# Moving the copy of the spread expert indices out of PSUM (`spread_choice`) from the vector engine to the scalar engine

A Trainium2 kernel in raw Bass, reviewed for correctness before it was run.

## The reference

~~~python
import math
import jax
import jax.numpy as jnp
from jax import lax
import numpy as np
D_MODEL = 1024
BATCH = 1
SEQ = 1024
DEPTH = 1
DEC_BATCH = 1
DEC_SEQ = 32
PAST_LEN = 2048
CHUNK = 64
N_META = 16
D_LRU = 512
LRU_BLOCKS = 8
LRU_BLOCK = D_LRU // LRU_BLOCKS
CONV_W = 4
LRU_C = 8.0
MLSTM_HEADS = 4
MLSTM_HEAD_DIM = 128
D_MLSTM = MLSTM_HEADS * MLSTM_HEAD_DIM
D_MIX = D_LRU + D_MLSTM
D_IN = 2 * D_LRU + 4 * D_MLSTM + 2 * MLSTM_HEADS
PEER_HEADS = 8
PEER_KEYS = 128
PEER_EXPERTS = PEER_KEYS * PEER_KEYS
PEER_QDIM = 256
PEER_HALF = PEER_QDIM // 2
PEER_TOPK = 16
PEER_BLOCK = 128
EPS = 1e-6
kernel_name = 'hymba_rglru_mlstm_peer_stream_step'
def rmsnorm(x, g):
    xf = x.astype(jnp.float32)
    y = xf * lax.rsqrt(jnp.mean(xf * xf, axis=-1, keepdims=True) + EPS)
    return (y * g.astype(jnp.float32)).astype(x.dtype)
def causal_conv(xl, hist, w, b):
    T = xl.shape[1]
    full = jnp.concatenate([hist.astype(xl.dtype), xl], axis=1)
    out = full[:, 0:T] * w[0]
    for j in range(1, CONV_W):
        out = out + full[:, j:j + T] * w[j]
    return out + b, full[:, -(CONV_W - 1):]
def rglru(xc, wa, ba, wx, bx, lam, h0, reset_first):
    B, T, _ = xc.shape
    xb = xc.reshape(B, T, LRU_BLOCKS, LRU_BLOCK)
    r = jax.nn.sigmoid(jnp.einsum('btni,nij->btnj', xb, wa).reshape(B, T, D_LRU).astype(jnp.float32) + ba.astype(jnp.float32))
    i = jax.nn.sigmoid(jnp.einsum('btni,nij->btnj', xb, wx).reshape(B, T, D_LRU).astype(jnp.float32) + bx.astype(jnp.float32))
    log_a = -LRU_C * r * jax.nn.softplus(-lam.astype(jnp.float32))
    a = jnp.exp(log_a)
    mult = jnp.sqrt(-jnp.expm1(2.0 * log_a))
    if reset_first:
        mult = mult.at[:, 0].set(1.0)
    bt = mult * i * xc.astype(jnp.float32)
    bt = bt.at[:, 0].add(a[:, 0] * h0)
    def comb(left, right):
        al, bl = left
        ar, br = right
        return al * ar, ar * bl + br
    _, h = lax.associative_scan(comb, (a, bt), axis=1)
    return h, h[:, -1]
def mlstm_chunk(carry, q, k, v, ig, lf):
    c_prev, n_prev, m_prev = carry
    L = q.shape[1]
    b = jnp.cumsum(lf, axis=1)
    causal = jnp.tril(jnp.ones((L, L), dtype=bool))[None, :, :, None]
    d = b[:, :, None, :] - b[:, None, :, :] + ig[:, None, :, :]
    d = jnp.where(causal, d, -jnp.inf)
    inter = b + m_prev[:, None, :]
    m_tok = jnp.maximum(inter, jnp.max(d, axis=2))
    w = jnp.exp(d - m_tok[:, :, None, :])
    s = jnp.einsum('blhd,bshd->blsh', q, k) * w
    decay = jnp.exp(inter - m_tok)
    num = decay[..., None] * jnp.einsum('blhd,bhde->blhe', q, c_prev) + jnp.einsum('blsh,bshe->blhe', s, v)
    den = decay * jnp.einsum('blhd,bhd->blh', q, n_prev) + jnp.sum(s, axis=2)
    h = num / jnp.maximum(jnp.abs(den), jnp.exp(-m_tok))[..., None]
    m_new = m_tok[:, -1]
    dec_prev = jnp.exp(b[:, -1] + m_prev - m_new)
    w_end = jnp.exp(b[:, -1:, :] - b + ig - m_new[:, None, :])
    c_new = dec_prev[..., None, None] * c_prev + jnp.einsum('bsh,bshd,bshe->bhde', w_end, k, v)
    n_new = dec_prev[..., None] * n_prev + jnp.einsum('bsh,bshd->bhd', w_end, k)
    return (c_new, n_new, m_new), h
def mlstm_run(carry, q, k, v, ig, lf, lead):
    B = q.shape[0]
    outs = []
    if lead > 0:
        carry, h_lead = mlstm_chunk(carry, q[:, :lead], k[:, :lead], v[:, :lead], ig[:, :lead], lf[:, :lead])
        outs.append(h_lead)
        q, k, v, ig, lf = q[:, lead:], k[:, lead:], v[:, lead:], ig[:, lead:], lf[:, lead:]
    T = q.shape[1]
    if T <= CHUNK:
        carry, h = mlstm_chunk(carry, q, k, v, ig, lf)
    else:
        n_chunks = T // CHUNK
        def to_chunks(t):
            return jnp.moveaxis(t.reshape((B, n_chunks, CHUNK) + t.shape[2:]), 1, 0)
        def step(c, xs):
            return mlstm_chunk(c, *xs)
        carry, h = lax.scan(step, carry, (to_chunks(q), to_chunks(k), to_chunks(v), to_chunks(ig), to_chunks(lf)))
        h = jnp.moveaxis(h, 0, 1).reshape((B, T) + h.shape[3:])
    outs.append(h)
    return carry, jnp.concatenate(outs, axis=1)
def mixer(xn, conv_hist, h0, c0, n0, m0, w_in, b_gates, conv_w, conv_b, lru_wa, lru_ba, lru_wx, lru_bx,
          lru_lambda, mlstm_norm, w_out, reset_first, lead):
    B, T, _ = xn.shape
    f32 = jnp.float32
    proj = xn @ w_in
    cuts = [D_LRU, 2 * D_LRU, 2 * D_LRU + D_MLSTM, 2 * D_LRU + 2 * D_MLSTM,
            2 * D_LRU + 3 * D_MLSTM, 2 * D_LRU + 4 * D_MLSTM]
    xl, gl, q, k, v, o, gates = jnp.split(proj, cuts, axis=-1)
    xc, conv_new = causal_conv(xl, conv_hist, conv_w, conv_b)
    h_lru, h_last = rglru(xc, lru_wa, lru_ba, lru_wx, lru_bx, lru_lambda, h0.astype(f32), reset_first)
    y_lru = h_lru * jax.nn.gelu(gl.astype(f32))
    hd = (B, T, MLSTM_HEADS, MLSTM_HEAD_DIM)
    qf = q.reshape(hd).astype(f32)
    kf = k.reshape(hd).astype(f32) * (MLSTM_HEAD_DIM ** -0.5)
    vf = v.reshape(hd).astype(f32)
    g = gates.astype(f32) + b_gates.astype(f32)
    ig = g[..., :MLSTM_HEADS]
    lf = jax.nn.log_sigmoid(g[..., MLSTM_HEADS:])
    carry0 = (c0.astype(f32), n0.astype(f32), m0.astype(f32))
    (c1, n1, m1), hm = mlstm_run(carry0, qf, kf, vf, ig, lf, lead)
    hm = hm * lax.rsqrt(jnp.mean(hm * hm, axis=-1, keepdims=True) + EPS)
    y_m = hm.reshape(B, T, D_MLSTM) * mlstm_norm.astype(f32) * jax.nn.sigmoid(o.astype(f32))
    y = jnp.concatenate([y_lru, y_m], axis=-1).astype(xn.dtype) @ w_out
    return y, (conv_new, h_last, c1, n1, m1)
def peer(xn, wq, keys1, keys2, u_tab, v_tab):
    B, T, D = xn.shape
    flat = xn.reshape(B * T, D)
    n_tok = B * T
    n_blk = -(-n_tok // PEER_BLOCK)
    flat = jnp.pad(flat, ((0, n_blk * PEER_BLOCK - n_tok), (0, 0))).reshape(n_blk, PEER_BLOCK, D)
    def block(xb):
        qh = (xb @ wq).reshape(PEER_BLOCK, PEER_HEADS, 2, PEER_HALF)
        s1 = jnp.einsum('thd,nd->thn', qh[:, :, 0], keys1).astype(jnp.float32)
        s2 = jnp.einsum('thd,nd->thn', qh[:, :, 1], keys2).astype(jnp.float32)
        v1, i1 = lax.top_k(s1, PEER_TOPK)
        v2, i2 = lax.top_k(s2, PEER_TOPK)
        cand = (v1[..., :, None] + v2[..., None, :]).reshape(PEER_BLOCK, PEER_HEADS, PEER_TOPK * PEER_TOPK)
        sc, ci = lax.top_k(cand, PEER_TOPK)
        e = (jnp.take_along_axis(i1, ci // PEER_TOPK, axis=-1) * PEER_KEYS
             + jnp.take_along_axis(i2, ci % PEER_TOPK, axis=-1))
        gate = jax.nn.softmax(sc, axis=-1)
        act = jax.nn.gelu(jnp.einsum('td,thkd->thk', xb, u_tab[e]).astype(jnp.float32)) * gate
        return jnp.einsum('thk,thkd->td', act.astype(xb.dtype), v_tab[e])
    out = lax.map(block, flat).reshape(n_blk * PEER_BLOCK, D)[:n_tok]
    return out.reshape(B, T, D)
def setup_inputs(seed: int = 0) -> dict:
    key = jax.random.key(seed)
    ks = jax.random.split(key, 32)
    f32 = jnp.float32
    def nrm(k, shape, scale):
        return jax.random.normal(k, shape, f32) * scale
    u = jax.random.uniform(ks[0], (DEPTH, D_LRU), f32, 0.9, 0.999)
    s = u ** (1.0 / LRU_C)
    lru_lambda = jnp.log(s) - jnp.log1p(-s)
    b_i = nrm(ks[1], (DEPTH, MLSTM_HEADS), 0.1)
    b_f = jnp.linspace(3.0, 6.0, MLSTM_HEADS, dtype=f32)[None, :] + nrm(ks[2], (DEPTH, MLSTM_HEADS), 0.1)
    return {
        'x_prompt': nrm(ks[3], (BATCH, SEQ, D_MODEL), 1.0),
        'x_sample': nrm(ks[4], (DEC_BATCH, DEC_SEQ, D_MODEL), 1.0),
        'state_conv': nrm(ks[5], (DEPTH, DEC_BATCH, CONV_W - 1, D_LRU), 1.0),
        'state_lru': nrm(ks[6], (DEPTH, DEC_BATCH, D_LRU), 0.5),
        'state_mlstm_c': nrm(ks[7], (DEPTH, DEC_BATCH, MLSTM_HEADS, MLSTM_HEAD_DIM, MLSTM_HEAD_DIM), 0.1),
        'state_mlstm_n': nrm(ks[8], (DEPTH, DEC_BATCH, MLSTM_HEADS, MLSTM_HEAD_DIM), 0.5),
        'state_mlstm_m': nrm(ks[9], (DEPTH, DEC_BATCH, MLSTM_HEADS), 1.0),
        'meta_tokens': nrm(ks[10], (N_META, D_MODEL), 1.0),
        'w_in': nrm(ks[11], (DEPTH, D_MODEL, D_IN), D_MODEL ** -0.5),
        'b_gates': jnp.concatenate([b_i, b_f], axis=-1),
        'conv_w': nrm(ks[12], (DEPTH, CONV_W, D_LRU), CONV_W ** -0.5),
        'conv_b': nrm(ks[13], (DEPTH, D_LRU), 0.02),
        'lru_wa': nrm(ks[14], (DEPTH, LRU_BLOCKS, LRU_BLOCK, LRU_BLOCK), LRU_BLOCK ** -0.5),
        'lru_ba': nrm(ks[15], (DEPTH, D_LRU), 0.02),
        'lru_wx': nrm(ks[16], (DEPTH, LRU_BLOCKS, LRU_BLOCK, LRU_BLOCK), LRU_BLOCK ** -0.5),
        'lru_bx': nrm(ks[17], (DEPTH, D_LRU), 0.02),
        'lru_lambda': lru_lambda,
        'mlstm_norm': 1.0 + nrm(ks[18], (DEPTH, D_MLSTM), 0.01),
        'w_out': nrm(ks[19], (DEPTH, D_MIX, D_MODEL), D_MIX ** -0.5),
        'norm_mix': 1.0 + nrm(ks[20], (DEPTH, D_MODEL), 0.01),
        'norm_ffn': 1.0 + nrm(ks[21], (DEPTH, D_MODEL), 0.01),
        'peer_wq': nrm(ks[22], (DEPTH, D_MODEL, PEER_HEADS * PEER_QDIM), D_MODEL ** -0.5),
        'peer_keys1': nrm(ks[23], (DEPTH, PEER_KEYS, PEER_HALF), PEER_HALF ** -0.5),
        'peer_keys2': nrm(ks[24], (DEPTH, PEER_KEYS, PEER_HALF), PEER_HALF ** -0.5),
        'peer_u': nrm(ks[25], (DEPTH, PEER_EXPERTS, D_MODEL), D_MODEL ** -0.5),
        'peer_v': nrm(ks[26], (DEPTH, PEER_EXPERTS, D_MODEL), PEER_HEADS ** -0.5),
        'norm_final': 1.0 + nrm(ks[27], (D_MODEL,), 0.01),
    }
def reference(x_prompt, x_sample, state_conv, state_lru, state_mlstm_c, state_mlstm_n, state_mlstm_m,
              meta_tokens, w_in, b_gates, conv_w, conv_b, lru_wa, lru_ba, lru_wx, lru_bx, lru_lambda,
              mlstm_norm, w_out, norm_mix, norm_ffn, peer_wq, peer_keys1, peer_keys2, peer_u, peer_v,
              norm_final):
    f32 = jnp.float32
    B = x_prompt.shape[0]
    meta = jnp.broadcast_to(meta_tokens[None].astype(x_prompt.dtype), (B, N_META, D_MODEL))
    hp = jnp.concatenate([meta, x_prompt], axis=1)
    hs = x_sample
    zero_conv = jnp.zeros((B, CONV_W - 1, D_LRU), x_prompt.dtype)
    zero_h = jnp.zeros((B, D_LRU), f32)
    zero_c = jnp.zeros((B, MLSTM_HEADS, MLSTM_HEAD_DIM, MLSTM_HEAD_DIM), f32)
    zero_n = jnp.zeros((B, MLSTM_HEADS, MLSTM_HEAD_DIM), f32)
    zero_m = jnp.zeros((B, MLSTM_HEADS), f32)
    p_states = []
    s_states = []
    for l in range(DEPTH):
        lw = (w_in[l], b_gates[l], conv_w[l], conv_b[l], lru_wa[l], lru_ba[l], lru_wx[l], lru_bx[l],
              lru_lambda[l], mlstm_norm[l], w_out[l])
        pw = (peer_wq[l], peer_keys1[l], peer_keys2[l], peer_u[l], peer_v[l])
        yp, stp = mixer(rmsnorm(hp, norm_mix[l]), zero_conv, zero_h, zero_c, zero_n, zero_m, *lw,
                        reset_first=True, lead=N_META)
        hp = hp + yp
        hp = hp + peer(rmsnorm(hp, norm_ffn[l]), *pw)
        ys, sts = mixer(rmsnorm(hs, norm_mix[l]), state_conv[l], state_lru[l], state_mlstm_c[l],
                        state_mlstm_n[l], state_mlstm_m[l], *lw, reset_first=False, lead=0)
        hs = hs + ys
        hs = hs + peer(rmsnorm(hs, norm_ffn[l]), *pw)
        p_states.append(stp)
        s_states.append(sts)
    y_prompt = rmsnorm(hp[:, N_META:], norm_final)
    y_sample = rmsnorm(hs, norm_final)
    conv_p = jnp.stack([st[0] for st in p_states])
    lru_p = jnp.stack([st[1] for st in p_states])
    c_p = jnp.stack([st[2] for st in p_states])
    n_p = jnp.stack([st[3] for st in p_states])
    m_p = jnp.stack([st[4] for st in p_states])
    conv_s = jnp.stack([st[0] for st in s_states])
    lru_s = jnp.stack([st[1] for st in s_states])
    c_s = jnp.stack([st[2] for st in s_states])
    n_s = jnp.stack([st[3] for st in s_states])
    m_s = jnp.stack([st[4] for st in s_states])
    return (y_prompt, y_sample, conv_p, lru_p, c_p, n_p, m_p, conv_s, lru_s, c_s, n_s, m_s)
_drawn_inputs = setup_inputs
def setup_inputs(seed=0):
    import zlib
    import numpy as np
    out = dict(_drawn_inputs(seed))
    spreads = {}
    factors = {'lru_ba': 8.0,
     'lru_bx': 6.818,
     'mlstm_norm': 27.238,
     'norm_mix': 3.183,
     'norm_ffn': 15.016,
     'norm_final': 38.593,
     'state_mlstm_n': 8.0,
     'state_mlstm_m': 5.001}
    for name, (base, spread) in spreads.items():
        noise = np.random.default_rng([zlib.crc32(name.encode()), seed]).standard_normal(out[name].shape)
        drawn = base * np.exp(spread * noise) if base else spread * noise
        out[name] = jnp.asarray(drawn.astype(out[name].dtype))
    for name, factor in factors.items():
        out[name] = (out[name] * factor).astype(out[name].dtype)
    return out
~~~

## The kernel before

This version passed the check below.

Parts that the change does not touch are left out, as marked.

~~~python
import numpy as np
import concourse.bass as bass
from concourse import mybir
from contextlib import ExitStack
D_MODEL = 1024
SEQ = 1024
SAMPLE = 32
META = 16
D_LRU = 512
HEADS = 4
HEAD = 128
CONV_W = 4
D_IN = 2 * D_LRU + 4 * HEADS * HEAD + 2 * HEADS
PEER_HEADS = 8
TOPK = 16
P = 128
CM = D_MODEL // P
FT = D_LRU // P
BLOCKS = SEQ // P
EPS = 1e-6
GELU_CUBIC = 0.044715
GELU_SCALE = -2.0 * (2.0 / np.pi) ** 0.5
COPIES = P // SAMPLE
RING = 10
SETS = 8
LAG = TOPK + 2
GROUPS = P // SAMPLE
QUERY_SLOTS = 5
VECS = 5 * FT + CM
MASKED = -1.0e30
HEAD_TICKS = TOPK
BLOCK_TICKS = PEER_HEADS * HEAD_TICKS
COPY_LAG = 2
QUERY_TICKS = 7
T_PICK = 10
T_NORM, T_XT, T_XT_OUT = 30, 35, 36
T_RESIDUAL = LAG + GROUPS
PARTS = (0, 2, 4, 5)
WIDE_PARTS = (0, 2, 3, 5)
OUT_PARTS = WIDE_PARTS + tuple(7 + t for t in WIDE_PARTS)
T_XL, T_GATES, T_GL, T_Q, T_K, T_V, T_O = 37, 43, 45, 52, 59, 66, 73
T_CONV = 44
T_ROWS = 46
T_GELU = 51
T_LRU = 55
T_CHUNK = 74
T_OUT = 91
T_NORM2 = 105
T_QUERY0 = 110
T_MIXER = T_NORM
T_SAMPLE_Q = 30
MIXER_PACE = 5
MIXER_LEAD = 3
# ... lines 54 to 59 left out
def program(nc, x_prompt, x_sample, meta, w_in, vecs, conv_w, b_gates, lru_wa, lru_wx, w_out, ffn_row, final_row,
            wq, keys, peer_u, peer_v, conv0, lru0, c0, m0, y_prompt, y_sample, conv_out, lru_out, c_out, m_out):
    fp32, u32 = mybir.dt.float32, mybir.dt.uint32
    ALU, ACT, AX = mybir.AluOpType, mybir.ActivationFunctionType, mybir.AxisListType
    ctx = ExitStack()
    with ctx:
        def sb(name, shape, dt=fp32):
            return ctx.enter_context(nc.sbuf_tensor(name, shape, dt))
        def sem(name):
            return ctx.enter_context(nc.semaphore(name))
# ... lines 70 to 105 left out
        G = sb("G", [P, FT, P])
# ... lines 107 to 111 left out
        C = sb("C", [P, HEADS, HEAD + 1])
# ... lines 113 to 145 left out
        BOTH = SAMPLE + META
        def wq_s(ft):
            return ring[:, ft % QUERY_SLOTS, :].rearrange("p (c t) -> p c t", c=CM)
        acc = ctx.enter_context(nc.psum_tensor("acc", [P, D_MODEL], fp32))
        xcur = ctx.enter_context(nc.psum_tensor("xcur", [P, D_MODEL], fp32))
        bank = [ctx.enter_context(nc.psum_tensor(f"bank{b}", [P, 512], fp32)) for b in range(4)]
# ... lines 152 to 217 left out
        LEAD = 2 * SAMPLE + LAG
# ... lines 219 to 240 left out
        def spread_bank(tick):
            return bD if 64 <= tick < 72 else bC if 80 <= tick < 104 else bB
        def spread_of(b):
            return b[:, 0:GROUPS * TOPK].rearrange("p (g j) -> p g j", g=GROUPS)
        def query_start(head):
            return T_QUERY0 + QUERY_TICKS * head
        def spread_tick(head):
            return query_start(head) + T_PICK - BLOCK_TICKS
        def rows_count(name):
# ... lines 250 to 332 left out
        def _(pool):
# ... lines 334 to 352 left out
            U, V = 0, 1
            def gathers(order, held):
# ... lines 355 to 357 left out
                for which, b, e in order:
                    if which == U and e % TOPK == 0:
                        pool.wait_ge(s_sel, heads_before(b) + e // TOPK + 1)
                    if which == V and b is not None and e % TOPK == 0:
                        pool.wait_ge(s_idxv, b * PEER_HEADS + e // TOPK + 1)
                    slot, _ = row_of(which, b, e)
                    old = last.get(slot)
# ... lines 365 to 390 left out
        def _(pe):
# ... lines 392 to 412 left out
            def mixer(v, w, n, full, tick, b=None):
# ... lines 414 to 437 left out
                if tick == T_GATES:
                    pe.wait_ge(s_win[6], 16)
                    if b is not None:
                        pe.wait_ge(s_idxv, b * PEER_HEADS + PEER_HEADS)
                        pe.wait_ge(s_coefv, b * PEER_HEADS + 2)
                    if n == P:
# ... lines 444 to 615 left out
            def query_sample(tick):
                ft = tick - T_SAMPLE_Q
                if 0 <= ft < 2 * PEER_HEADS:
                    if ft == 0:
                        pe.wait_ge(s_x2, 1)
                    pe.wait_ge(s_wq_s[ft % QUERY_SLOTS], ft // QUERY_SLOTS * 16 + 16)
                    group, at = divmod(ft, 2 * COPIES)
                    q, half = divmod(at, 2)
                    out = acc[SAMPLE * q:SAMPLE * q + SAMPLE, 512 * group + P * half:512 * group + P * half + P]
# ... lines 625 to 646 left out
            def add_residual(b, tick):
                g = tick - T_RESIDUAL
                if not 0 <= g < GROUPS:
                    return
                if g == 0:
                    pe.wait_ge(s_h2, streams_before(b) + 1)
                for half in range(2):
                    lo = SAMPLE * ((g + GROUPS // 2 * half) % GROUPS)
                    last = mm(acc[lo:lo + SAMPLE, 512 * half:512 * half + 512], ident[:, SAMPLE * g:SAMPLE * g + SAMPLE],
                              h[:, 512 * half:512 * half + 512], start=False, stop=False)
                if g == GROUPS - 1:
                    last.then_inc(s_acc0, 1)
            def spread_rows(out, values, done):
                for g in range(GROUPS):
                    last = mm(spread_of(out)[:, g, :], takes[:, g, :], values)
                last.then_inc(done, 1)
            def spread_choice(b, head):
                if is_count(b, 0) and head == 0:
                    pe.wait_ge(s_takes, 1)
                pe.wait_ge(s_sel, heads_before(b) + head + 1)
                at = spread_tick(head)
                if at >= 2:
                    copied = b * PEER_HEADS + (at - 2) // TOPK
                else:
                    copied = (b - 1) * PEER_HEADS + (min(at, 0) + BLOCK_TICKS - 2) // TOPK
                if copied > 0:
                    pe.wait_ge(s_coefv, copied)
                spread_rows(bB, ef[:, :], s_idx_ps)
            def spread_coef(b, g, tick, more):
                pe.wait_ge(s_coef, heads_before(b) + g + 1)
                if spread_bank(tick) is bB:
                    at = TOPK * g + TOPK + 1
                    seen = sum(1 for head in range(PEER_HEADS) if spread_tick(head) <= at)
                    if b < BLOCKS - 1:
                        seen += sum(1 for head in range(PEER_HEADS) if spread_tick(head) + BLOCK_TICKS <= at)
                    pe.wait_ge(s_idxv, b * PEER_HEADS + seen)
                if more:
                    if tick == 3 * TOPK + 1:
# ... lines 685 to 692 left out
            def expert_sum(b, j):
# ... lines 694 to 696 left out
                pe.wait_ge(s_wv, experts_before(b) + j + 1)
                final = j == n - 1 if b is None else j >= n - GROUPS
                opens = b is not None and j < GROUPS
                if b is not None and j == 0:
                    pe.wait_ge(s_acc_out, streams_before(b))
                for half in range(2):
                    lo = 0 if b is None else SAMPLE * ((j + GROUPS // 2 * half) % GROUPS)
                    last = mm(acc[lo:lo + SAMPLE, 512 * half:512 * half + 512], wv[:, j % SETS, :],
                              ring[:, slot, 512 * half:512 * half + 512], start=opens, stop=final)
                last.then_inc(s_vsum, 1)
            def beside(b, tick, more):
                for head in range(PEER_HEADS):
                    query(b, head, tick + BLOCK_TICKS - query_start(head))
                    if tick == spread_tick(head):
                        spread_choice(b, head)
                if tick % TOPK == 1 and tick > TOPK:
                    spread_coef(b, tick // TOPK - 1, tick, more)
                if more:
                    mixer(b + 3, b + 2, P, True, tick, b)
                    for head in range(PEER_HEADS):
                        query(b + 1, head, tick - query_start(head))
                        if tick - BLOCK_TICKS == spread_tick(head):
                            spread_choice(b + 1, head)
            for tick in range(T_MIXER, BLOCK_TICKS):
                mixer(0, 0, SAMPLE, True, tick)
            for tick in range(T_MIXER, BLOCK_TICKS):
                mixer(1, 1, META, False, tick)
                query_sample(tick)
            take_up(None)
            for step in range(LAG + MIXER_LEAD):
                if MIXER_LEAD <= step < SAMPLE - LAG + MIXER_LEAD:
                    expert_sum(None, step - MIXER_LEAD)
                for t in range(T_MIXER + MIXER_PACE * step, T_MIXER + MIXER_PACE * (step + 1)):
                    mixer(2, 1, P, True, t)
                    for head in range(PEER_HEADS):
                        if t < BLOCK_TICKS:
                            query(0, head, t - query_start(head))
                        if t < BLOCK_TICKS and t - BLOCK_TICKS == spread_tick(head):
                            spread_choice(0, head)
            for tick in range(LAG):
                expert_sum(None, SAMPLE - LAG + tick)
                beside(0, tick, False)
            for b in range(BLOCKS - 1):
                for tick in range(LAG, BLOCK_TICKS):
                    expert_sum(b, tick - LAG)
                    add_residual(b, tick)
# ... lines 743 to 748 left out
            b = BLOCKS - 1
            for tick in range(LAG, BLOCK_TICKS):
                expert_sum(b, tick - LAG)
                add_residual(b, tick)
# ... lines 753 to 758 left out
        def _(act):
# ... lines 760 to 775 left out
            def rows_out(b, width, name):
                act.wait_ge(s_rows_ps, rows_count(name))
                a(rowbuf[name][0:BOTH, :], b[0:BOTH, 0:width], ACT.Copy).then_inc(s_rowbuf, 1)
            def mixer(v, w, n, full, tick):
                m = BOTH if is_count(v, 0) else n
                if is_count(v, 0):
                    if tick == T_XL:
                        rows_out(bA, 512, "xl")
                    if tick == T_GATES:
                        rows_out(bB, 2 * HEADS, "gates")
                    if tick == T_GL:
                        rows_out(bC, 512, "gl")
# ... lines 788 to 791 left out
                if full and tick == T_NORM:
# ... lines 793 to 796 left out
                    link(a(junk, xn[0:m, :], ACT.Square, accum_out=stat[0:m, 0:1]))
                    a(h[0:n, :], xn[0:n, :], ACT.Copy)
                    link(rstd(m, 0, D_MODEL))
                    a(xn[0:m, :], xn[0:m, :], ACT.Copy, scale=stat[0:m, 2:3]).then_inc(s_xn, 1)
                if full and tick == T_XT_OUT:
                    act.wait_ge(s_small, 64)
                    act.wait_ge(s_xt_ps, projected(v))
                    for c in range(CM):
                        last = a(xT[:, c, 0:m], by4(bank[2 + c // 4])[:, c % 4, 0:m], ACT.Copy, scale=vec[:, nmix][:, c:c + 1])
                    last.then_inc(s_xt, 1)
                if tick == T_XL + 5:
# ... lines 808 to 811 left out
                    act.wait_ge(s_xl_ps, v + 1)
                    a(xl[:, :, CONV_W - 1:CONV_W - 1 + n], by4(bA)[:, :, 0:n], ACT.Copy).then_inc(s_xl, 1)
                if tick == T_ROWS - 1:
                    act.wait_ge(s_g_ps, v + 1)
                    if looped(v):
                        act.wait_ge(s_sel, w * PEER_HEADS - 6)
                    act.wait_ge(s_setup, 1)
                    a(rows[0][:, 0:n], bB[0:HEADS, P:P + n], ACT.Identity, scale=-1.0, bias=nbf[:, :]).then_inc(s_fneg, 1)
                if tick == T_ROWS + 1:
                    act.wait_ge(s_fabs, v + 1)
                    link(a(rows[1][:, 0:n], rows[1][:, 0:n], ACT.Exp, scale=-1.0))
                    a(rows[1][:, 0:n], rows[1][:, 0:n], ACT.Ln, bias=1.0).then_inc(s_fln, 1)
                if full and tick == T_GELU:
                    act.wait_ge(s_gl_ps, w + 1)
                    a(G[:, :, 0:n], by4(bC)[:, :, 0:n], ACT.Copy)
                    a(t3[:, :, 0:n], by4(bC)[:, :, 0:n], ACT.Square).then_inc(s_gl, 1)
                if full and tick == T_GELU + 2:
# ... lines 829 to 836 left out
                if full and tick == T_Q + 6:
                    act.wait_ge(s_q_ps, w + 1)
                    a(qT[:, :, 0:n], by4(bD)[:, :, 0:n], ACT.Copy).then_inc(s_q, 1)
                if tick == T_K + 7:
                    act.wait_ge(s_k_ps, v + 1)
                    a(kT[:, :, 0:n], by4(bC)[:, :, 0:n], ACT.Copy, scale=float(HEAD) ** -0.5).then_inc(s_k, 1)
                if tick == T_LRU + 1:
                    act.wait_ge(s_ri_ps, v + 1)
                    for f in range(FT):
                        a(t1[:, f, 0:n], by4(bA)[:, f, 0:n], ACT.Exp, scale=-1.0, bias=neg[:, f:f + 1])
                    for f in range(FT):
                        last = a(t2[:, f, 0:n], by4(bB)[:, f, 0:n], ACT.Exp, scale=-1.0, bias=neg[:, FT + f:FT + f + 1])
                    last.then_inc(s_ri_exp, 1)
                if tick == T_LRU + 3:
# ... lines 851 to 858 left out
                if full and tick == T_V + 6:
                    act.wait_ge(s_v_ps, projected(v))
                    a(vt[0:m, :, 0:HEAD], by4(bB)[0:m, :, :], ACT.Copy).then_inc(s_v, 1)
                if tick == T_LRU + 12:
                    act.wait_ge(s_m2, v + 1)
                    link(a(t1[:, :, 0:n], t1[:, :, 0:n], ACT.Ln))
                    a(t1[:, :, 0:n], t1[:, :, 0:n], ACT.Exp, scale=0.5).then_inc(s_mult, 1)
                if tick == T_V + 5:
                    act.wait_ge(s_cols_ps, v + 1)
                    a(cols[tokens_of(v, n), 0:3, :], bD[tokens_of(v, n), 0:12].rearrange("p (a h) -> p a h", a=3), ACT.Copy)
                    a(cols[:, 4, :], bD[:, 16:20], ACT.Copy).then_inc(s_cols, 1)
                if full and tick == T_CHUNK + 2:
                    act.wait_ge(s_wmask, w + 1)
# ... lines 872 to 887 left out
                if full and tick == T_OUT - 1:
                    act.wait_ge(s_ym_ps, w + 1)
                    for f in range(HEADS):
                        last = a(xc[:, f, 0:n], by4(bC)[:, f, 0:n], ACT.Copy, scale=vec[:, mnorm][:, f:f + 1])
                    last.then_inc(s_ymT, 1)
                if full and tick == T_NORM2 + 1:
# ... lines 894 to 896 left out
                if full and tick == T_NORM2 + 4:
                    act.wait_ge(s_x2_ps, w + 1)
                    to = xT_s if is_count(v, 0) else xT
                    a(to[:, 0:4, 0:n], by4(bC)[:, :, 0:n], ACT.Copy)
                    a(to[:, 4:8, 0:n], by4(bD)[:, :, 0:n], ACT.Copy).then_inc(s_x2, 1)
            def weigh(hh, chosen):
                act.wait_ge(s_gmax, chosen)
                g = gate[:, TOPK * hh:TOPK * hh + TOPK]
                a(g, g, ACT.Exp, bias=gmax[:, hh:hh + 1], accum_out=gsum[:, hh:hh + 1]).then_inc(s_gate, 1)
            def query(b, head, step):
                half = (step - 1) // 2
                if step in (1, 3):
                    ft = 2 * head + half
                    act.wait_ge(s_qp_ps, b * 16 + ft + 1)
                    if ft >= 2:
                        act.wait_ge(s_score, b * 16 + ft - 1)
                    a(q2[:, half, :], bank[2 + half][:, 0:P], ACT.Copy).then_inc(s_q2, 1)
                if step == 8:
                    weigh(head, heads_before(b) + head + 1)
            def query_sample(tick):
                for group in range(2):
                    if tick == T_SAMPLE_Q + 8 * group + 8:
                        act.wait_ge(s_qs_tile, 8 * group + 8)
                        a(qrow_s, acc[:, 512 * group:512 * group + 256], ACT.Copy).then_inc(s_qrow, 1)
                    if tick == T_SAMPLE_Q + 8 * group + 10:
                        act.wait_ge(s_qs_ps, group + 1)
                        a(q2_s[:, :, :], acc[:, 512 * group + 256:512 * group + 512].rearrange("p (f t) -> p f t", f=2),
                          ACT.Copy).then_inc(s_q2s, 1)
                    if tick == T_SAMPLE_Q + 8 * group + 15:
                        weigh(PEER_HEADS - 2 + group, group + 1)
            def take_over(b):
                act.wait_ge(s_xn2, streams_before(b) + 1)
                act.wait_ge(s_x2, streams_before(b) + 1)
                if b is None:
                    for q in range(COPIES):
                        last = a(xcur[SAMPLE * q:SAMPLE * q + SAMPLE, :], xn[0:SAMPLE, :], ACT.Copy)
                else:
                    act.wait_ge(s_dot, experts_before(b))
                    last = a(xcur[:, :], xn[:, :], ACT.Copy)
                last.then_inc(s_xcur, 1)
            def gelu_exp(b, g):
                act.wait_ge(s_arg, heads_before(b) + g + 1)
                act.wait_ge(s_gate, heads_before(b) + g + 1)
                hh = column(b, TOPK * g) // TOPK
                total = gsum[:, hh:hh + 1]
                link(a(gl_a[:, :], gl_a[:, :], ACT.Exp, scale=GELU_SCALE * GELU_CUBIC))
                link(a(gl_a[:, :], gl_a[:, :], ACT.Ln, scale=total, bias=total))
                a(gl_a[:, :], gl_a[:, :], ACT.Exp, scale=-1.0).then_inc(s_gexp, 1)
            def spread_coef(b, g, tick):
                act.wait_ge(s_coef_ps, b * PEER_HEADS + g + 1)
                act.wait_ge(s_wv, experts_before(b))
                for q in range(COPIES):
                    mine = slice(SAMPLE * q, SAMPLE * q + SAMPLE)
                    last = a(coefv[mine, TOPK * g:TOPK * g + TOPK].rearrange("p (g k) -> p g k", g=GROUPS),
                             spread_of(spread_bank(tick))[mine, :, GROUPS * q:GROUPS * q + GROUPS], ACT.Copy)
                last.then_inc(s_coefv, 1)
            def weights(b, j):
                if b is None:
                    if j % TOPK == 0:
                        act.wait_ge(s_coef, heads_before(b) + j // TOPK + 1)
                    at = coef[:, column(b, j):column(b, j) + 1]
                else:
                    if j % TOPK == 0:
                        act.wait_ge(s_coefv, b * PEER_HEADS + j // TOPK + 1)
                    at = coefv[:, group_column(j):group_column(j) + 1]
                if b is not None or j >= SETS:
                    act.wait_ge(s_vsum, experts_before(b) + j - SETS + 1)
                a(wv[:, j % SETS, :], rep[:, :], ACT.Copy, scale=at).then_inc(s_wv, 1)
            def take_sums(b):
                n = n_experts(b)
                act.wait_ge(s_vsum, experts_before(b) + n)
                y = xn[0:n, :]
                if b is None:
                    last = a(y, acc[0:n, :], ACT.Copy)
                else:
                    a(y[:, 0:512], acc[:, 0:512], ACT.Copy)
                    for to, of in ((0, 64), (64, 0)):
                        last = a(y[to:to + 64, 512:1024], acc[of:of + 64, 512:1024], ACT.Copy)
                last.then_inc(s_acc_out, 1)
            def square_sums(b):
                n = n_experts(b)
                y = xn[0:n, :]
                junk = xc[:, :, :].rearrange("p f t -> p (f t)")[0:n, :]
                act.wait_ge(s_acc_out, streams_before(b) + 1)
                link(a(junk, y[:, 0:512], ACT.Square, accum_out=stat[0:n, 8:9]))
                link(a(junk, y[:, 512:1024], ACT.Square, accum_out=stat[0:n, 7:8]))
                link(a(stat[0:n, 6:7], stat[0:n, 7:8], ACT.Identity, bias=stat[0:n, 8:9]))
                rstd(n, 6, D_MODEL).then_inc(s_rstd_y, 1)
            def finish(b, tick):
                done = b - 1 if b else None
                if tick == LAG:
                    restart()
                if tick == LAG + 1:
                    square_sums(done)
            def beside(b, tick, more):
                for head in range(PEER_HEADS):
                    query(b, head, tick + BLOCK_TICKS - query_start(head))
                if tick % TOPK == 1 and tick > TOPK:
                    spread_coef(b, tick // TOPK - 1, tick)
                if more:
                    mixer(b + 3, b + 2, P, True, tick)
                    for head in range(PEER_HEADS):
                        query(b + 1, head, tick - query_start(head))
            nc.scalar.preload_act_table_set("natural_log_exp_and_others")
            act.wait_ge(s_const, 6)
            act.wait_ge(s_setup_a, 1)
            a(sp_t[:, 1, :], sp_t[:, 1, :], ACT.Exp, scale=-1.0).then_inc(s_setup_e, 1)
            act.wait_ge(s_setup_e, 1)
            a(sp_t[:, 2, :], sp_t[:, 1, :], ACT.Ln, bias=1.0).then_inc(s_setup_l, 1)
            for tick in range(T_MIXER, BLOCK_TICKS):
                mixer(0, 0, SAMPLE, True, tick)
            take_over(None)
            for g in range(GROUPS):
                last = a(takes[:, g, :].rearrange("p (q t) -> p q t", q=COPIES),
                         spread(ident[:, SAMPLE * g:SAMPLE * g + SAMPLE].unsqueeze(1), 1, COPIES), ACT.Copy)
            last.then_inc(s_takes, 1)
            for tick in range(T_MIXER, BLOCK_TICKS):
                mixer(1, 1, META, False, tick)
                query_sample(tick)
            for step in range(LAG + MIXER_LEAD):
                if step == MIXER_LEAD:
                    gelu_exp(None, 0)
                if MIXER_LEAD <= step < SAMPLE - LAG + MIXER_LEAD:
                    weights(None, step - MIXER_LEAD)
                for t in range(T_MIXER + MIXER_PACE * step, T_MIXER + MIXER_PACE * (step + 1)):
                    mixer(2, 1, P, True, t)
                    for head in range(PEER_HEADS):
                        if t < BLOCK_TICKS:
                            query(0, head, t - query_start(head))
            take_over(0)
            gelu_exp(None, 1)
            for tick in range(LAG):
                weights(None, SAMPLE - LAG + tick)
                if tick == LAG - 1:
                    take_sums(None)
                if tick == TOPK:
                    gelu_exp(0, 0)
                beside(0, tick, False)
            for b in range(BLOCKS - 1):
                for tick in range(LAG, BLOCK_TICKS):
                    if tick % TOPK == 0:
                        gelu_exp(b, tick // TOPK - 1)
                    weights(b, tick - LAG)
                    finish(b, tick)
                    beside(b, tick, True)
                take_over(b + 1)
                for tick in range(LAG):
                    if tick == 0:
                        gelu_exp(b, PEER_HEADS - 1)
                    if tick == TOPK:
                        gelu_exp(b + 1, 0)
                    weights(b, P - LAG + tick)
                    if tick == LAG - 1:
                        take_sums(b)
                    if tick == 1:
                        spread_coef(b, PEER_HEADS - 1, tick)
                    beside(b + 1, tick, False)
            b = BLOCKS - 1
            for tick in range(LAG, BLOCK_TICKS):
                if tick % TOPK == 0:
                    gelu_exp(b, tick // TOPK - 1)
# ... lines 1058 to 1069 left out
        def _(dve):
# ... lines 1071 to 1111 left out
            def choose(scores, temp, hh, chosen, step):
                less, sums = temp[:, 0:TOPK * TOPK], temp[:, TOPK * TOPK:2 * TOPK * TOPK]
                square = [P, 2, TOPK, TOPK]
                hits = temp.rearrange("p (w k j) -> p w k j", w=2, k=TOPK)
                mine = slice(TOPK * hh, TOPK * hh + TOPK)
                if step == 0:
                    top16(scores[0], less[:, 0:P], tops[:, 0, :], topi[:, 0, :])
                if step == 1:
                    top16(scores[1], less[:, P:2 * P], tops[:, 1, :], topi[:, 1, :])
                    tt(sums.rearrange("p (a b) -> p a b", a=TOPK), spread(tops[:, 0, :].unsqueeze(2), 2, TOPK),
                       spread(tops[:, 1, :].unsqueeze(1), 1, TOPK), ALU.add).then_inc(s_topk, 1)
                best, among = gate[:, mine], ci[:, 0, :]
                if step == 2:
                    dve.wait_ge(s_topk, chosen)
# ... lines 1126 to 1128 left out
                    link(dve.max(best[:, 8:16], less))
                if step == 3:
                    dve.max_index(among[:, 0:8], best[:, 0:8], sums)
                    link(dve.max_index(among[:, 8:16], best[:, 8:16], less))
                    ts(gmax[:, hh:hh + 1], best[:, 0:1], -1.0, None, ALU.mult).then_inc(s_gmax, 1)
                    ts(ci[:, 1, :], among, 4, None, ALU.logical_shift_right)
                    link(ts(ci[:, 2, :], among, TOPK - 1, None, ALU.bitwise_and))
                if step == 4:
                    link(tt(hits, ci[:, 1:3, :].unsqueeze(3).to_broadcast(square),
                            iota[:, :].unsqueeze(1).unsqueeze(1).to_broadcast(square), ALU.is_equal))
                    link(tt(hits, hits, topi[:, :, :].unsqueeze(2).to_broadcast(square), ALU.mult))
                if step == 5:
                    link(dve.tensor_reduce(eh[:, :, :], hits, AX.X, ALU.add))
                    link(stt(ef[:, :], eh[:, 0, :], float(P), eh[:, 1, :], ALU.mult, ALU.add))
                    dve.tensor_copy(idx[:, mine], ef[:, :]).then_inc(s_sel, 1)
            def query(b, head, step):
                step -= 4
                if not 0 <= step < 6:
                    return
                if step == 0:
                    dve.wait_ge(s_score, b * 16 + 2 * head + 2)
                    held()
                if step == 5:
                    if head >= PEER_HEADS - SAMPLE // TOPK:
                        dve.wait_ge(s_vsum, SAMPLE)
                pair_of = [bA[:, P * half:P * half + P] for half in range(2)]
                choose(pair_of, choice, head, heads_before(b) + head + 1, step)
            def spread_choice(b, head):
                dve.wait_ge(s_idx_ps, b * PEER_HEADS + head + 1)
                for q in range(COPIES):
                    mine = slice(SAMPLE * q, SAMPLE * q + SAMPLE)
                    last = dve.tensor_copy(idxv[mine, TOPK * head:TOPK * head + TOPK].rearrange("p (g k) -> p g k", g=GROUPS),
                                           spread_of(bB)[mine, :, GROUPS * q:GROUPS * q + GROUPS])
                last.then_inc(s_idxv, 1)
            def query_sample(tick):
                for group in range(2):
                    step = tick - (T_SAMPLE_Q + 8 * group + 12)
                    if 0 <= step < 6:
                        if step == 0:
                            dve.wait_ge(s_score_s, group + 1)
                        pair_of = [acc[:, 512 * group + P * half:512 * group + P * half + P] for half in range(2)]
                        choose(pair_of, choice_s, PEER_HEADS - 2 + group, group + 1, step)
            def mixer(v, w, n, full, tick):
                if tick in (T_CONV, T_CONV + 1):
                    if tick == T_CONV:
                        dve.wait_ge(s_xl, v + 1)
                    for j in range(CONV_W // 2):
                        j += CONV_W // 2 * (tick - T_CONV)
                        for f in range(FT):
                            src = xl[:, f, j:j + n]
                            if j == 0:
                                last = ts(xc[:, f, 0:n], src, cw[:, f, 0:1], vec[:, convb][:, f:f + 1], ALU.mult, ALU.add)
                            else:
                                last = stt(xc[:, f, 0:n], src, cw[:, f, j:j + 1], xc[:, f, 0:n], ALU.mult, ALU.add)
                        if j < CONV_W - 1:
                            link(last)
                        else:
                            last.then_inc(s_xc, 1)
                if tick == T_CONV + 2:
                    dve.wait_ge(s_xc, v + 1)
                    link(dve.tensor_copy(xl[:, :, 0:CONV_W - 1], xl[:, :, n:n + CONV_W - 1]))
# ... lines 1190 to 1192 left out
                if tick == T_ROWS + 2:
                    dve.wait_ge(s_fln, v + 1)
                    link(stt(rows[1][:, 0:n], rows[0][:, 0:n], 0.0, rows[1][:, 0:n], ALU.max, ALU.add))
                    link(dve.tensor_tensor_scan(rows[2][:, 0:n], ones4[:, 0:n], rows[1][:, 0:n], 0.0, ALU.mult, ALU.subtract))
                    link(stt(rows[3][:, 0:n], bB[0:HEADS, 0:n], bg[:, 0:1], rows[2][:, 0:n], ALU.add, ALU.subtract))
                    link(dve.tensor_tensor_scan(rows[4][:, 0:n], rows[3][:, 0:n], rows[3][:, 0:n], mst[:, :], ALU.max, ALU.max))
                    ts(rows[5][:, 0:n], rows[4][:, 0:n], -1.0, None, ALU.mult)
# ... lines 1200 to 1248 left out
                if tick == T_V + 7:
                    dve.wait_ge(s_kt_ps, v + 1)
                    dve.wait_ge(s_cols, v + 1)
                    mine = tokens_of(v, n)
                    tt(kw[mine, :, :], by4(bC)[mine, :, :], spread(cols[mine, 2, :].unsqueeze(2), 2, HEAD), ALU.mult).then_inc(s_kw, 1)
                if full and tick == T_CHUNK + 1:
                    dve.wait_ge(s_bc_ps, w + 1)
                    tt(t3[0:n, :, 0:n], by4(bA)[0:n, :, 0:n], spread(mask[0:n, 0:n].unsqueeze(1), 1, HEADS), ALU.add).then_inc(s_wmask, 1)
                    dve.wait_ge(s_q, w + 1)
                    tt(t2[:, :, 0:n], by4(bB)[:, :, 0:n], qT[:, :, 0:n], ALU.mult).then_inc(s_qd, 1)
                if full and tick == T_CHUNK + 5:
                    dve.wait_ge(s_w, w + 1)
# ... lines 1261 to 1311 left out
                dve.wait_ge(s_row[slot], arrived)
                row = ring[:, slot, :]
                stt(row, row, 1.0, xcur[:, :], ALU.mult, ALU.mult, accum_out=dots[:, column(b, e):column(b, e) + 1]).then_inc(s_dot, 1)
            def gelu_arg(b, g):
                first = column(b, TOPK * g)
                d = dots[:, first:first + TOPK]
                dve.wait_ge(s_dot, experts_before(b) + TOPK * g + TOPK)
                link(tt(gl_a[:, :], d, d, ALU.mult))
                link(stt(gl_a[:, :], gl_a[:, :], 1.0 / GELU_CUBIC, d, ALU.add, ALU.mult))
                ts(gl_a[:, :], gl_a[:, :], -25.5 / GELU_CUBIC, None, ALU.max).then_inc(s_arg, 1)
                dve.wait_ge(s_gate, heads_before(b) + g + 1)
                link(tt(gl_b[:, :], d, gate[:, first:first + TOPK], ALU.mult))
            def coefficients(b, g):
                dve.wait_ge(s_gexp, heads_before(b) + g + 1)
                tt(coef[:, column(b, TOPK * g):column(b, TOPK * g) + TOPK], gl_a[:, :], gl_b[:, :], ALU.mult).then_inc(s_coef, 1)
            def dots_of(b, e):
                dot(b, e)
                if e % TOPK == TOPK - 1:
                    gelu_arg(b, e // TOPK)
            def finish(b):
                n = n_experts(b)
                dve.wait_ge(s_rstd_y, streams_before(b) + 1)
                y = xn[0:n, :]
                stt(y, y, stat[0:n, 8:9], final_bc[0:n, :], ALU.mult, ALU.mult).then_inc(s_y, 1)
            def beside(b, tick, more):
                for head in range(PEER_HEADS):
                    query(b, head, tick + BLOCK_TICKS - query_start(head))
                    if tick == spread_tick(head) + COPY_LAG:
                        spread_choice(b, head)
                if more:
                    mixer(b + 3, b + 2, P, True, tick)
                    for head in range(PEER_HEADS):
                        query(b + 1, head, tick - query_start(head))
                        if tick - BLOCK_TICKS == spread_tick(head) + COPY_LAG:
                            spread_choice(b + 1, head)
            dve.wait_ge(s_const, 6)
            setup()
            for tick in range(T_MIXER, BLOCK_TICKS):
                mixer(0, 0, SAMPLE, True, tick)
            dve.wait_ge(s_state_out, 64)
            dve.memset(xl[:, :, 0:CONV_W - 1], 0.0)
            dve.memset(hst[:, :], 0.0)
            dve.memset(C[:, :, :], 0.0)
            dve.memset(mst[:, :], 0.0).then_inc(s_reset, 1)
            dve.wait_ge(s_reset, 1)
            for tick in range(T_MIXER, BLOCK_TICKS):
                mixer(1, 1, META, False, tick)
                query_sample(tick)
            for e in range(LAG):
                dots_of(None, e)
            for step in range(LAG + MIXER_LEAD):
                if step == MIXER_LEAD:
                    coefficients(None, 0)
                if MIXER_LEAD <= step < SAMPLE - LAG + MIXER_LEAD:
                    dots_of(None, LAG + step - MIXER_LEAD)
                for t in range(T_MIXER + MIXER_PACE * step, T_MIXER + MIXER_PACE * (step + 1)):
                    mixer(2, 1, P, True, t)
                    for head in range(PEER_HEADS):
                        if t < BLOCK_TICKS:
                            query(0, head, t - query_start(head))
                        if t < BLOCK_TICKS and t - BLOCK_TICKS == spread_tick(head) + COPY_LAG:
                            spread_choice(0, head)
            for tick in range(LAG):
                dots_of(0, tick)
                if tick == TOPK:
                    coefficients(0, 0)
                if tick == 0:
                    coefficients(None, 1)
                beside(0, tick, False)
            for b in range(BLOCKS - 1):
                restart()
                for tick in range(LAG, BLOCK_TICKS):
                    if tick == LAG + 3:
                        finish(b - 1 if b else None)
                    dots_of(b, tick)
                    if tick % TOPK == 0:
                        coefficients(b, tick // TOPK - 1)
                    beside(b, tick, True)
                for tick in range(LAG):
                    if tick == 0:
                        coefficients(b, PEER_HEADS - 1)
                    dots_of(b + 1, tick)
                    if tick == TOPK:
                        coefficients(b + 1, 0)
                    beside(b + 1, tick, False)
            restart()
            b = BLOCKS - 1
            for tick in range(LAG, BLOCK_TICKS):
                if tick == LAG + 3:
                    finish(b - 1)
# ... lines 1402 to 1407 left out
def kernel(**inputs):
# ... lines 1409 to 1450 left out
    aps = [nc.dram_tensor(k, v.shape, fp32, kind="ExternalInput").ap() for k, v in ins.items()]
    aps += [nc.dram_tensor(k, s, fp32, kind="ExternalOutput").ap() for k, s in outs.items()]
# ... lines 1453 to 1463 left out
~~~

## The change

The vector engine carries the dot products, the top-k selection and the index copies, so the change hands the index copies to the scalar engine. `spread_choice` on the scalar engine waits for the PE's spread in `bB`, copies four 32-partition groups into `idxv` with `ACT.Copy`, and raises `s_idxv` as before. The calls keep their ticks (`spread_tick(head) + COPY_LAG`) in `beside` and in the prologue, and the PE and pool programs stay as they are.

~~~diff
--- before.py
+++ after.py
@@ -949,8 +949,15 @@
                     mine = slice(SAMPLE * q, SAMPLE * q + SAMPLE)
                     last = a(coefv[mine, TOPK * g:TOPK * g + TOPK].rearrange("p (g k) -> p g k", g=GROUPS),
                              spread_of(spread_bank(tick))[mine, :, GROUPS * q:GROUPS * q + GROUPS], ACT.Copy)
                 last.then_inc(s_coefv, 1)
+            def spread_choice(b, head):
+                act.wait_ge(s_idx_ps, b * PEER_HEADS + head + 1)
+                for q in range(COPIES):
+                    mine = slice(SAMPLE * q, SAMPLE * q + SAMPLE)
+                    last = a(idxv[mine, TOPK * head:TOPK * head + TOPK].rearrange("p (g k) -> p g k", g=GROUPS),
+                             spread_of(bB)[mine, :, GROUPS * q:GROUPS * q + GROUPS], ACT.Copy)
+                last.then_inc(s_idxv, 1)
             def weights(b, j):
                 if b is None:
                     if j % TOPK == 0:
                         act.wait_ge(s_coef, heads_before(b) + j // TOPK + 1)
@@ -990,14 +997,18 @@
                     square_sums(done)
             def beside(b, tick, more):
                 for head in range(PEER_HEADS):
                     query(b, head, tick + BLOCK_TICKS - query_start(head))
+                    if tick == spread_tick(head) + COPY_LAG:
+                        spread_choice(b, head)
                 if tick % TOPK == 1 and tick > TOPK:
                     spread_coef(b, tick // TOPK - 1, tick)
                 if more:
                     mixer(b + 3, b + 2, P, True, tick)
                     for head in range(PEER_HEADS):
                         query(b + 1, head, tick - query_start(head))
+                        if tick - BLOCK_TICKS == spread_tick(head) + COPY_LAG:
+                            spread_choice(b + 1, head)
             nc.scalar.preload_act_table_set("natural_log_exp_and_others")
             act.wait_ge(s_const, 6)
             act.wait_ge(s_setup_a, 1)
             a(sp_t[:, 1, :], sp_t[:, 1, :], ACT.Exp, scale=-1.0).then_inc(s_setup_e, 1)
@@ -1022,8 +1033,10 @@
                     mixer(2, 1, P, True, t)
                     for head in range(PEER_HEADS):
                         if t < BLOCK_TICKS:
                             query(0, head, t - query_start(head))
+                        if t < BLOCK_TICKS and t - BLOCK_TICKS == spread_tick(head) + COPY_LAG:
+                            spread_choice(0, head)
             take_over(0)
             gelu_exp(None, 1)
             for tick in range(LAG):
                 weights(None, SAMPLE - LAG + tick)
@@ -1152,15 +1165,8 @@
                     if head >= PEER_HEADS - SAMPLE // TOPK:
                         dve.wait_ge(s_vsum, SAMPLE)
                 pair_of = [bA[:, P * half:P * half + P] for half in range(2)]
                 choose(pair_of, choice, head, heads_before(b) + head + 1, step)
-            def spread_choice(b, head):
-                dve.wait_ge(s_idx_ps, b * PEER_HEADS + head + 1)
-                for q in range(COPIES):
-                    mine = slice(SAMPLE * q, SAMPLE * q + SAMPLE)
-                    last = dve.tensor_copy(idxv[mine, TOPK * head:TOPK * head + TOPK].rearrange("p (g k) -> p g k", g=GROUPS),
-                                           spread_of(bB)[mine, :, GROUPS * q:GROUPS * q + GROUPS])
-                last.then_inc(s_idxv, 1)
             def query_sample(tick):
                 for group in range(2):
                     step = tick - (T_SAMPLE_Q + 8 * group + 12)
                     if 0 <= step < 6:
@@ -1335,16 +1341,12 @@
                 stt(y, y, stat[0:n, 8:9], final_bc[0:n, :], ALU.mult, ALU.mult).then_inc(s_y, 1)
             def beside(b, tick, more):
                 for head in range(PEER_HEADS):
                     query(b, head, tick + BLOCK_TICKS - query_start(head))
-                    if tick == spread_tick(head) + COPY_LAG:
-                        spread_choice(b, head)
                 if more:
                     mixer(b + 3, b + 2, P, True, tick)
                     for head in range(PEER_HEADS):
                         query(b + 1, head, tick - query_start(head))
-                        if tick - BLOCK_TICKS == spread_tick(head) + COPY_LAG:
-                            spread_choice(b + 1, head)
             dve.wait_ge(s_const, 6)
             setup()
             for tick in range(T_MIXER, BLOCK_TICKS):
                 mixer(0, 0, SAMPLE, True, tick)
@@ -1368,10 +1370,8 @@
                     mixer(2, 1, P, True, t)
                     for head in range(PEER_HEADS):
                         if t < BLOCK_TICKS:
                             query(0, head, t - query_start(head))
-                        if t < BLOCK_TICKS and t - BLOCK_TICKS == spread_tick(head) + COPY_LAG:
-                            spread_choice(0, head)
             for tick in range(LAG):
                 dots_of(0, tick)
                 if tick == TOPK:
                     coefficients(0, 0)
~~~

## The check

The check is the build for the chip, then a run in the instruction-level simulator with its race detector on. The run must end, and the outputs must be finite and agree with the reference within bounds. The ways it can end:

A. it passes
B. a data race: two accesses to the same memory (SBUF, PSUM or DRAM) that nothing orders, a PSUM bank conflict among them
C. a semaphore race: a wait that different increments can meet, or an increment or clear that is not ordered with a wait and can change what the wait sees
D. deadlock or hang: instructions wait on each other for ever, whether the build finds the cycle, the simulator stops, or the run times out
E. NaN or inf turns up in an output or on the way
F. wrong values: finite, but they differ from the reference by more than the check allows
G. a read of memory that was never written or still holds another tile's data, or an access out of bounds
H. the build refuses the kernel: no space, an operand or instruction that the hardware rules do not allow, or a check of the builder such as low-precision accumulation
I. the chip stops the program with an error

## The review, before the run

**Counts and calls.** `spread_tick(head)` is -8 + 7·head, so with `COPY_LAG` the copies fall on ticks -6, 1, 8, 15, 22, 29, 36 and 43. Head 0 is copied at tick 122 of the previous block, or at t = 122 of the prologue. Head 1 is copied at tick 1 of its own block. Each head is called once per block, and `s_idxv` now has one incrementer, the scalar engine. Totals are unchanged.

**dtype and shape.** Indices are whole numbers below 16384, exact in fp32. The slices have the same form as the existing scalar `spread_coef`. Safe.

**Reuse of `idxv` (pool reads, scalar writes).** `weights(b, j)` waits on `s_vsum` for row j-8. By each copy, the previous block's rows for that head have been consumed. For head 4 at tick 22, rows up to 124 are done and row 79 is needed. Safe.

**Reuse of `bB` between heads (PE writes, scalar reads).** `s_sel` used to imply the previous head's copy, because both came from the vector engine; it no longer does. In the block loops the PE's `expert_sum` waits on `s_wv` of the same tick. That scalar instruction follows all scalar copies of earlier ticks, and the Trainium skill's PSUM page calls the ScalarE queue strict FIFO. The previous copy is five ticks earlier, so this holds.

In the prologue, PE head 1 at t = 127 follows the scalar copy at t = 122 only through head 2's `s_q2` wait. That wait is in left-out code. A small race risk remains.

**`T_GATES`.** At tick 43 the PE waits for `b * PEER_HEADS + PEER_HEADS`. The scalar copy of head 7 at tick 43 needs only the PE's tick 42 and earlier. No cycle.

**`spread_coef` against `spread_choice`, the least trusted place.** On the PE, `spread_coef` in `bB` waits `s_idxv >= b * PEER_HEADS + seen`.
- At tick 17 `seen` is 4, and the last copy is at tick 15.
- At tick 33 it is 6, and the last copy is at tick 29.
- At tick 49 it is 8, and the last copy is at tick 43. These three are fine.

The last group, g = 7, runs at tick 1 of the following block. There `at` = 16·7 + 17 = 129, all 8 heads count, and `spread_tick(head) + BLOCK_TICKS <= at` adds heads 0 (120) and 1 (127) of block b+1. `spread_bank(1)` is `bB`, so the PE waits for `s_idxv >= 8b + 10`.

The tenth increment is head 1 of block b+1, copied at tick 1 in `beside(b + 1, tick, False)`. The scalar program at that tick reads:

`if tick == 1: spread_coef(b, PEER_HEADS - 1, tick)`
`beside(b + 1, tick, False)`

So the scalar engine first executes `act.wait_ge(s_coef_ps, b * PEER_HEADS + g + 1)`, a wait for 8b + 8. The PE produces that increment only after its `s_idxv` wait. With b = 0, `s_idxv` stands at 9: eight heads of block 0 plus head 0 of block 1. The PE waits for 10, the scalar engine waits for `s_coef_ps` = 8, and the copy giving the tenth increment sits behind the scalar wait.

Nothing else raises either semaphore, so the two engines wait on each other and the rest stall behind them. The old code escaped this because the vector engine made the copy and never waits on `s_coef_ps`. Inside `beside` the copy precedes `spread_coef`; only this explicit tick-1 call has the opposite order.

**Numerics and unwritten reads.** Nothing new.

Chances: A 3%, B 6%, C 1%, D 87%, E 0.5%, F 1%, G 0.5%, H 0.5%, I 0.5%.

Forecast: D

## The result

The version deadlocked.

~~~text
DeadlockException: Deadlock detected!
simulate(): machine quiescent with 5 timeline(s) still parked — deadlock:
  core 0 I-13234: parked on SemWait { wait: SyncWait { sync_type: semaphore, id: 149, ant_name: Some("s_idxv"), wait_mode: sem_ge_imm, wait_value: Some(10), wait_reg: None }, receive_overhead_ns: 12 }
  core 0 I-193: parked on SemWait { wait: SyncWait { sync_type: semaphore, id: 217, ant_name: Some("s_qp_ps"), wait_mode: sem_ge_imm, wait_value: Some(23), wait_reg: None }, receive_overhead_ns: 0 }
  core 0 I-21692: parked on SemWait { wait: SyncWait { sync_type: semaphore, id: 150, ant_name: Some("s_coef_ps"), wait_mode: sem_ge_imm, wait_value: Some(8), wait_reg: None }, receive_overhead_ns: 4 }
  core 0 I-2197: parked on SemWait { wait: SyncWait { sync_type: semaphore, id: 146, ant_name: Some("s_vsum"), wait_mode: sem_ge_imm, wait_value: Some(145), wait_reg: None }, receive_overhead_ns: 8 }
  core 0 I-27366: parked on SemWait { wait: SyncWait { sync_type: semaphore, id: 219, ant_name: Some("s_score"), wait_mode: sem_ge_imm, wait_value: Some(24), wait_reg: None }, receive_overhead_ns: 11 }
  Core 0: PE waits for ACT, ACT waits for PE.
  Core 0: PE is stuck at I-13234 (EventSemaphore, just before kernel.py:393): s_idxv (Sem149) is 9 and must be >= 10. ACT I-21701 (Activation, kernel.py:769) would add 1, but comes 8 instructions after I-21692, where ACT is stuck; 54 more instructions would add to it.
  Core 0: ACT is stuck at I-21692 (EventSemaphore, just before kernel.py:769): s_coef_ps (Sem150) is 7 and must be >= 8. PE I-13238 (Matmult, kernel.py:393) would add 1, but comes 4 instructions after I-13234, where PE is stuck; 56 more instructions would add to it.
  Core 0: DVE is stuck at I-27366 (EventSemaphore, just before kernel.py:1120): s_score (Sem219) is 22 and must be >= 24. PE I-13263 (Matmult, kernel.py:393) would add 1, but comes 24 instructions after I-13234, where PE is stuck; 105 more instructions would add to it.
  Core 0: PL is stuck at I-2197 (EventSemaphore, just before kernel.py:375): s_vsum (Sem146) is 144 and must be >= 145. PE I-13242 (Matmult, kernel.py:393) would add 1, but comes 7 instructions after I-13234, where PE is stuck; 911 more instructions would add to it.
  Core 0: SP is stuck at I-193 (EventSemaphore, just before kernel.py:273): s_qp_ps (Sem217) is 22 and must be >= 23. PE I-13256 (Matmult, kernel.py:393) would add 1, but comes 19 instructions after I-13234, where PE is stuck; 105 more instructions would add to it.
~~~

## The repair

A later version passed the same check. Against the failing version:

~~~diff
--- before.py
+++ after.py
@@ -24,19 +24,19 @@
 RING = 10
 SETS = 8
 LAG = TOPK + 2
 GROUPS = P // SAMPLE
 QUERY_SLOTS = 5
 VECS = 5 * FT + CM
 MASKED = -1.0e30
 HEAD_TICKS = TOPK
 BLOCK_TICKS = PEER_HEADS * HEAD_TICKS
-COPY_LAG = 2
+COPY_LAG = 1
 QUERY_TICKS = 7
 T_PICK = 10
 T_NORM, T_XT, T_XT_OUT = 30, 35, 36
 T_RESIDUAL = LAG + GROUPS
 PARTS = (0, 2, 4, 5)
 WIDE_PARTS = (0, 2, 3, 5)
 OUT_PARTS = WIDE_PARTS + tuple(7 + t for t in WIDE_PARTS)
 T_XL, T_GATES, T_GL, T_Q, T_K, T_V, T_O = 37, 43, 45, 52, 59, 66, 73
 T_CONV = 44
~~~

## Why

**Code order on PE.** In tick 1 after block b, PE runs the last coefficient spread of block b (g = 7) into `bB`. Before it writes, `spread_coef` waits with `pe.wait_ge(s_idxv, b * PEER_HEADS + seen)`. Here `at` = 16·7 + 17 = 129. All eight heads of block b count. The line `spread_tick(head) + BLOCK_TICKS <= at` adds heads 0 (120) and 1 (127) of block b+1. With b = 0 the wait is for 10. The matmuls that raise `s_coef_ps` follow this wait.

**Code order on ACT.** In the same tick the scalar loop has

`if tick == 1: spread_coef(b, PEER_HEADS - 1, tick)`

ahead of `beside(b + 1, tick, False)`. The first begins with `act.wait_ge(s_coef_ps, b * PEER_HEADS + g + 1)`, which is 8 for b = 0. The second contains the moved `spread_choice`. `spread_tick(1)` is -1, so with `COPY_LAG = 2` the copy of head 1 of block 1 falls exactly on tick 1, behind that wait.

**The cycle.** When ACT reaches tick 1, `s_idxv` is 9: eight heads of block 0, plus head 0 of block 1, copied at tick 122. PE needs the tenth increment, and ACT holds it behind its wait on `s_coef_ps`. ACT needs the eighth `s_coef_ps`, and PE holds it behind its wait on `s_idxv`. The tool prints these numbers: `s_idxv (Sem149) is 9 and must be >= 10` and `s_coef_ps (Sem150) is 7 and must be >= 8`. It also says the missing ACT increment comes 8 instructions after the stuck wait, and the missing PE increment 4 instructions after its own.

The other three engines are bystanders; each waits for a later PE matmul. DVE waits for `s_score` = 24, which is 16·1 + 2·3 + 2, the start of head 3's choice in block 1 at tick 7. DVE had therefore passed tick 1, where the earlier version had it make this copy. That version passed because DVE's copy did not stand behind ACT's wait on `s_coef_ps`.

**PE's wait is needed.** Index spreads and this coefficient spread both go through `spread_of` in `bB`, the same 64 columns. In the failing version, dropping the wait would let PE overwrite indices not yet copied.

**The repair.** `COPY_LAG = 1` is its only changed line. The scalar copies move to ticks -7, 0, 7, 14, 21, 28, 35 and 42. Head 1 of block b+1 is copied at tick 0, in the `beside(b + 1, ...)` call one trip before the tick-1 `spread_coef`. Its own wait, on `s_idx_ps`, is met by PE's spread at tick 127 of block b. The tenth increment no longer stands behind the `s_coef_ps` wait, so the cycle is gone in every block. PE's guard on `bB` is untouched, so nothing is silenced. The cure does rest on tick arithmetic: restoring a lag of 2, or moving `T_PICK` or `QUERY_TICKS`, could put the copy behind the wait again.

Calling `beside` before `spread_coef` at tick 1 in the scalar loop should also break the cycle (not run).

**Not settled.** PE's call at tick 1 is in left-out lines; that it follows `expert_sum` is inferred from `s_vsum` standing at 144 = 32 + 112. The failing run does not show whether a lag of 2 had any other fault later. Whether the move to ACT gains time is not shown.

## On a chip

It would hang on a chip too. The cycle lies in the program order and semaphore waits of two engines, both in the code, and the Trainium skill's page on debugging hangs lists an unsatisfiable set of semaphore waits as a cause of kernel hangs. No chip run is shown.

## The review in hindsight

The forecast was right, and so were its numbers. The deciding step was to evaluate `seen` for g = 7, the one group whose spread runs in the next block, getting `8b + 10`. It then placed the tenth increment in the scalar program: "the copy giving the tenth increment sits behind the scalar wait". The tool confirms 9 against 10 and the wait for 8.

One sentence was too broad: "Inside `beside` the copy precedes `spread_coef`; only this explicit tick-1 call has the opposite order." The second added call, `spread_choice(b + 1, head)` under `if more:`, comes after `spread_coef`. It is harmless, because it fires at tick 122 and the last `spread_coef` in `beside` is at tick 113, where PE's wait counts no head of block b+1 (120 > 113), but that deserved its own check.

The prologue doubt about `bB` between heads 0 and 1 stayed open because it leaned on a left-out wait. No race is reported in the failing run before it stopped, and the repaired version, which copies one tick earlier, passes with the race detector on.

## What to carry to other kernels

When work that raises a semaphore moves to another engine, correct totals are not enough: the increment now stands behind every earlier wait in the new engine's program. For each waiter on that semaphore, find what it produces after its wait, and check that the new engine does not wait for that product, directly or through another engine, ahead of the moved increment. Do this at block boundaries and at calls outside the regular per-tick helper, where two pieces of work can share a tick in the opposite order.
